# A change to a kernel

A Trainium2 kernel in raw Bass. Each change is traced through the code before it is run; then its result is given, and at the end why.

## The inputs

From the reference program:

~~~python
D_MODEL = 1024
BATCH = 1
SEQ = 512
DEPTH = 2
D_CONV = D_MODEL
CONV_WIDTH = 3
RET_HEADS = 4
RET_QK_DIM = 128
RET_V_DIM = 256
RET_QK = RET_HEADS * RET_QK_DIM
RET_V = RET_HEADS * RET_V_DIM
CHUNK = 128
ROPE_BASE = 10000.0
D_FF = 4 * D_MODEL
EPS = 1e-6
MAX_START = 1024
IN_SIZES = (D_CONV, D_CONV, D_CONV, RET_QK, RET_QK, RET_V, RET_V, D_MODEL, D_MODEL)
D_IN = 3 * D_CONV + 2 * RET_QK + 2 * RET_V + 2 * D_MODEL
DEPTH_2 = 1
GRID_W = 64
CTX_LEN = 256
N_MIXERS = 2
N_MOD = 6
NORM_EPS = 1e-6
NA_HEADS = 16
NA_HEAD_DIM = D_MODEL // NA_HEADS
NA_WIN_H = 8
NA_WIN_W = 16
HY_FILTER_WIDTH = 64
HY_EMB_DIM = 33
HY_BANDS = (HY_EMB_DIM - 1) // 2
HY_SHORT_WIDTH = 3
HY_DECAY_TARGET = 1e-2
HY_SHORT_DECAY_PCT = 0.3
HY_LONG_DECAY_PCT = 1.5
D_FF_2 = 2816
FFN_CONV_WIDTH = 3
_drawn_inputs = setup_inputs
def setup_inputs(seed=0):
    out = dict(first_inputs(seed))
    for name, value in second_inputs(seed + 1).items():
        if name != "x":
            out[name + "_2"] = value
    return out
def setup_inputs(seed=0):
    import zlib
    import numpy as np
    out = dict(_drawn_inputs(seed))
    spreads = {}
    factors = {'ret_norm': 6.576,
     'norm_final': 2.727,
     'l0_norm1_2': 7.842,
     'l0_na_q_gain_2': 8.0,
     'l0_na_k_gain_2': 8.0,
     'l0_na_rpb_2': 8.0,
     'l0_ffn_conv_b_2': 31.567,
     'l0_norm2_2': 8.0}
    for name, (base, spread) in spreads.items():
        noise = np.random.default_rng([zlib.crc32(name.encode()), seed]).standard_normal(out[name].shape)
        drawn = base * np.exp(spread * noise) if base else spread * noise
        out[name] = __import__('jax').numpy.asarray(drawn.astype(out[name].dtype))
    for name, factor in factors.items():
        out[name] = (out[name] * factor).astype(out[name].dtype)
    return out
~~~

## The kernel

This version passes the check below. Parts that the changes do not touch are left out, as marked.

~~~python
from contextlib import ExitStack
import numpy as np
import concourse.bass as bass
from concourse import mybir
F32 = mybir.dt.float32
F32R = mybir.dt.float32r
I32 = mybir.dt.int32
ACT = mybir.ActivationFunctionType
ALU = mybir.AluOpType
AX_X = mybir.AxisListType.X
P = 128
D = 1024
DT = D // P
S = 512
# ... lines 15 to 40 left out
JOB_FF = JOB_O + O_JOBS
FF_GROUP_JOBS = 2 * DT
LAYER_JOBS = JOB_FF + FF_GROUPS * FF_GROUP_JOBS
# ... lines 44 to 66 left out
NH, HD = 16, 64
# ... lines 68 to 89 left out
OWN_V = [[(VA, slice(0, 64)), (VC, slice(0, P))], [(VC, slice(0, P)), (VE, slice(64, P))]]
FAST = ((0, 1), (0, 2), (0, 3), (1, 1), (1, 2))
FAST_JOBS = {L * LAYER_JOBS + JOB_FF + g * FF_GROUP_JOBS + 2 * j: (L, g, j)
             for L, g in FAST for j in range(DT // 2)}
PAIR_OF = {n: i for i, n in enumerate(sorted(FAST_JOBS))}
# ... lines 95 to 97 left out
PIECES = ("A11", "S3", "S2", "S4", "A12", "S1", "A22")
PLACE = {"A11": 0, "S3": 1, "S2": 2, "S4": 3, "A12": 4, "S1": 6, "A22": 7}
# ... lines 100 to 144 left out
def build(nc, x, ctx_in, weights, mod_weights, params, positions, decay, key_mask, rpb, block_ones, ident, out):
# ... lines 146 to 149 left out
    with ctx:
# ... lines 151 to 244 left out
        ps = ctx.enter_context(nc.psum_tensor("ps", [P, 8, 512], F32))
# ... lines 246 to 252 left out
        SUM_OF_BANK = {"S3": 5, "S4": 5, "S2": 6, "S1": 6}
# ... lines 254 to 327 left out
        item_ready = {kind: sem(f"item_{kind}_ready") for kind in ("kc", "k", "q")}
        vt_ready = sem("vt_ready")
        v_mm = sem("v_mm")
        v_ready = sem("v_ready")
        bias_cleared = sem("bias_cleared")
        bias_ready = sem("bias_ready")
        s_ready = sem("s_ready")
        min_ready = sem("min_ready")
        exp_ready = sem("exp_ready")
        inv_ready = sem("inv_ready")
        prob_ready = sem("prob_ready")
        turned = sem("turned")
        pt_ready = sem("pt_ready")
        weighed = sem("weighed")
        o_split = sem("o_split")
        piece_summed = {piece: sem(f"{piece}_summed") for piece in ("S1", "S2", "S3", "S4")}
        piece_high = {piece: sem(f"{piece}_high") for piece in PIECES if piece != "A22"}
        piece_low = {piece: sem(f"{piece}_low") for piece in PIECES if piece != "A22"}
        piece_used = {piece: sem(f"{piece}_used") for piece in PIECES if piece != "S4"}
        first_copied = sem("first_copied")
        second_kept = sem("second_kept")
        third_kept = sem("third_kept")
        c22_added = sem("c22_added")
        c21_added = sem("c21_added")
        diff_ready = sem("diff_ready")
        diff_scaled = sem("diff_scaled")
        t_whole = sem("t_whole")
        t_high = sem("t_high")
        t_ready = sem("t_ready")
        e_squared = sem("e_squared")
        conv_ready = sem("conv_ready")
        out_stored = sem("out_stored")
        by_group = mod[:, :].rearrange("p (g s w) -> p g s w", s=MOD_GROUP, w=2)
        def vector(which, m=0, who=0):
            if who:
                return mod_ctx[:, (which * DT + m) * 2:(which * DT + m) * 2 + 1]
            at_tile = MOD_ORDER.index(which * DT + m)
            return mod[:, at_tile * 2:at_tile * 2 + 1]
        def all_of(which, who=0):
            if who:
                return mod_ctx[:, 2 * which * DT:2 * (which + 1) * DT].rearrange(
                    "p (g s w) -> p g s w", s=MOD_CTX, w=2)[:, :, :, 0]
            if which < 2:
                g = which * DT // MOD_CTX
                return by_group[:, g:g + DT // MOD_CTX, 0:MOD_CTX, 0]
            first = MOD_ORDER.index(which * DT)
            return mod[:, 2 * first:2 * (first + DT)].rearrange("p (g s w) -> p g s w", s=MOD_CTX, w=2)[:, :, :, 0]
        def by_tile(ap, first, count, offset=0):
            return ap[:, offset + 2 * first:offset + 2 * (first + count)].rearrange("p (s w) -> p s w", w=2)[:, :, 0]
        def by_column(ap):
            return ap.rearrange("p (r c) -> p c r", c=GRID_W)
        def g_kept(m):
            return early[:, m, :] if m < EARLY_G else Cf[:, m, :]
        def centered(tile):
            return Cf[:, 6 + tile % 2, :]
        def qk_place(job):
            return (job % 2) * RH + job // 2
        def v_columns(tile):
            return slice(tile // TOK * V_WIDE, (tile // TOK + 1) * V_WIDE)
        def in_columns(ap):
            return ap.rearrange("p (c r) -> p c r", r=GRID_H)
        def job_of(T, kind):
            return ATT_JOB + 3 * T + ("k", "q", "v").index(kind)
        def ctx_values(T):
            return ps[:, CTX_BANK, CTX:2 * CTX] if T else ps[:, OUT_BANK, 0:CTX]
        def ctx_sums(T):
            return ps[:, CTX_BANK, CTX:2 * CTX] if T else ps[:, SUM_BANK, 0:CTX]
        def place(piece, pair):
            return PLACE[piece] + (2 * (pair % 2) if piece == "S4" else 0)
        def raw_of(piece, n):
# ... lines 398 to 404 stand in the diff
            return ap.rearrange("p (a n) -> p a n", n=HALF_T)
        def free_of(engine, piece, n):
            j, i = FAST_JOBS[n][2], PAIR_OF[n]
            if j == 0:
                engine.wait_ge(jobs_done, n + place(piece, i) // 2 + 1)
            elif piece == "S4":
                engine.wait_ge(jobs_done, n + 2)
            else:
                engine.wait_ge(piece_used[piece], i)
        def head_bias(head, kind):
            o = (head % BIAS_SLOTS) * BIAS_LEN + kind * KEYS
            own = bias[:, o:o + KEYS]
            return bass.AP(tensor=own.tensor, offset=own.offset,
                           ap=[list(own.ap[0]), [BIAS_SLOTS * BIAS_LEN - o, 2], [1, KEYS]])
        block = ctx.enter_context(nc.Block())
        @block.sync
        def _(sp):
            for j in range(X_PARTS):
                part, cols = slice(j * X_PART, (j + 1) * X_PART), slice(0, BLK)
                if j == 0:
                    sp.dma_start(X[:, 0, :], x[:, 0, :]).then_inc(first_tile_loaded, 16)
                    sp.dma_start(w_raw[:, 0, 0:V_WIDE], weights[0][:, 0:V_WIDE]).then_inc(first_weights_loaded, 16)
                    part, cols = slice(1, X_PART), slice(V_WIDE, BLK)
                sp.dma_start(X[:, part, :], x[:, part, :]).then_inc(x_loaded[j], 16)
                sp.dma_start(w_raw[:, j, cols], weights[j][:, cols]).then_inc(w_loaded[j], 16)
                if j == 1:
                    sp.dma_start(z_pos[:, :], positions).then_inc(positions_loaded, 16)
            def load_rounds(first, last):
                with sp.Fori(first, last) as i:
                    for q in range(RING):
                        sp.wait_ge(w_lo_ready, i * RING + (q - RING + 1))
                        sp.dma_start(w_raw[:, q, :], weights[i * RING + q]).then_inc(w_loaded[q], 16)
            def load(n):
                before = n - RING
                if before - before % 2 in PAIR_OF:
                    if before % 2 == 0:
                        sp.wait_ge(w_lo_ready, before + 2)
                        sp.wait_ge(piece_summed["S1"], PAIR_OF[before] + 1)
                else:
                    sp.wait_ge(w_lo_ready, before + 1)
                sp.dma_start(w_raw[:, n % RING, :], weights[n]).then_inc(w_loaded[n % RING], 16)
            sp.wait_ge(first_low, 2)
            done = 1
            for L, g in FAST:
                start = (L * LAYER_JOBS + JOB_FF + g * FF_GROUP_JOBS) // RING + 1
                if start > done:
                    load_rounds(done, start)
                for n in range(start * RING, start * RING + DT):
                    load(n)
                done = start + DT // RING
            load_rounds(done, ATT_ROUND)
            def load_reach(head):
                if head + 2 < NH:
                    sp.wait_ge(bias_ready, head + 1)
                    sp.dma_start(toeplitz[:, head % 2, :], rpb[head + 2]).then_inc(toep_loaded[head % 2], 16)
            for n in range(ATT_JOB, ATT_JOB + 2 * RING - 1):
                load(n)
            for T in range(TILES):
                n = ATT_JOB + 3 * T + 2 * RING - 1
                load(n)
                load_reach(2 * T)
                load(n + 1)
                load_reach(2 * T + 1)
                load(n + 2)
            load(WO_JOB + 2 * RING - 1)
            load_rounds(WO_ROUND + 2, ROUNDS)
            for m in range(DT):
                if m == DT - 1:
                    sp.wait_ge(last_half, 1)
                    sp.dma_start(out[:, m, 0:S // 2], X[:, m, 0:S // 2]).then_inc(out_stored, 16)
# ... lines 475 to 481 left out
        def _(pool):
            def low(n, q, hi=None, lo=None, first=False):
# ... lines 484 to 486 left out
                for c in range(V_WIDE if first else 0, BLK, LOW_COLS):
                    last = nc.gpsimd.tensor_tensor(lo[:, c:c + LOW_COLS], w_raw[:, q, c:c + LOW_COLS],
# ... lines 489 to 494 left out
            def piece_lows(piece, n):
# ... lines 496 to 498 left out
                if piece == "S2":
# ... lines 500 to 504 left out
                for c in range(0, V_WIDE, LOW_COLS):
                    last = nc.gpsimd.tensor_tensor(set_lo[:, s, c:c + LOW_COLS], whole[:, c:c + LOW_COLS],
# ... lines 507 to 513 left out
            for L in range(DEPTH):
# ... lines 515 to 525 left out
                for g in range(FF_GROUPS):
# ... lines 527 to 530 left out
                    for piece in ("A11", "S2", "A12", "S4", "A22"):
                        piece_lows(piece, n)
                    for j in range(DT // 2):
                        m = n + 2 * j
                        if j:
                            piece_lows("S1", m)
# ... lines 537 to 544 left out
            def head_biases(head):
# ... lines 546 to 551 left out
                for kind in range(3):
# ... lines 553 to 555 left out
                    last = nc.gpsimd.tensor_tensor(
# ... lines 557 to 576 left out
        def _(pe):
            def product(dst, w, xs, start, stop, joined=False):
                for a, (l, r) in enumerate(((0, 0), (0, 1), (1, 0))):
# ... lines 580 to 609 left out
            def fast_pair(n, part):
# ... lines 611 to 620 left out
                elif part == 7:
                    quarter("S3", n, c21, T(T3), start=True)
                elif part == 6:
                    pe.wait_ge(first_copied, i + 1)
                    quarter("S2", n, c12, T(T2))
# ... lines 626 to 628 left out
                elif part == 5:
                    pe.wait_ge(second_kept, i + 1)
                    quarter("S1", n, c12, T(T1))
# ... lines 632 to 637 left out
            def turn_mod(L, g):
# ... lines 639 to 645 left out
                for s, src in enumerate(summed):
# ... lines 647 to 771 left out
            for L in range(DEPTH):
# ... lines 773 to 791 left out
                for g in range(FF_GROUPS):
# ... lines 793 to 795 left out
                    if (L, g) in FAST:
# ... lines 797 to 799 left out
                        for j, m in enumerate(pairs):
# ... lines 801 to 845 left out
            def dense(T, kind, first, last):
                n = job_of(T, kind)
                if first == 0:
                    pe.wait_ge(w_lo_ready, n + 1)
                    if kind == "k" and T:
                        pe.wait_ge(sq_ready["q"], T)
                    if kind == "q" and T:
                        pe.wait_ge(vt_ready, 2 * T)
                    if kind == "v":
                        pe.wait_ge(sq_ready["k"], T + 1)
                for k in range(first, last):
                    if T == 0 and kind == "k":
                        pe.wait_ge(tiles_ready, ATT_TILE + (k + 1))
                    mm = product(ps[:, n % 2, :], weight_tiles(n, k), (H_hi[:, k, :], H_lo[:, k, :]),
                                 k == 0, k == DT - 1)
                if last == DT:
                    mm.then_inc(jobs_done, 1)
# ... lines 863 to 872 left out
                    pe.wait_ge(root_ready["kc"], T + 1)
                dst = ctx_values(T) if kind == "v" else ps[:, CTX_BANK, 0:CTX]
                for k in range(DT):
                    if T == 0 and kind == "k":
                        pe.wait_ge(hc_ready, k + 1)
                    mm = product(dst, weight_tiles(n, k), (HC_hi[:, k, :], HC_lo[:, k, :]), k == 0, k == DT - 1)
                mm.then_inc(ctx_mm, 1)
            def head_sums(T, kind):
                pe.wait_ge(sq_ready[kind], T + 1)
                if kind == "kc":
                    dst, src = ctx_sums(T), sq_kc
                    pe.wait_ge(vt_ready, 2 * T)
                elif kind == "k":
                    dst, src = ps[:, SUM_BANK, :], sq_k
                    pe.wait_ge(v_ready, 2 * T)
                    if T == 0:
                        pe.wait_ge(root_ready["kc"], 1)
                else:
                    dst, src = ps[:, SUM_BANK, :], sq_q
                    pe.wait_ge(root_ready["k"], T + 1)
                nc.tensor.matmul(dst, block_sb[:, :], src[:, :], start=True, stop=True).then_inc(sum_ready[kind], 1)
            def turn_values(T, part):
                if part == 0:
                    pe.wait_ge(vt_ready, 2 * T + 2)
                    pe.wait_ge(root_ready["q"], T + 1)
                else:
                    pe.wait_ge(v_ready, 2 * T + 1)
                for c, tile in enumerate(range(4) if part == 0 else range(4, 7)):
                    if tile < len(V_STARTS):
                        src = vt[:, V_STARTS[tile]:V_STARTS[tile] + P]
                    else:
                        src = vt_ctx[:, (tile - 5) * P:(tile - 4) * P]
                    mm = nc.tensor.transpose(ps[:, SUM_BANK, c * P:(c + 1) * P], src, ident_sb[:, :])
                mm.then_inc(v_mm, 1)
            def scores(g):
                T, i = divmod(g, STEPS)
                if i == 0:
                    for kind in ("k", "q", "kc"):
                        pe.wait_ge(item_ready[kind], T + 1)
                if g:
                    pe.wait_ge(min_ready, 2 * g)
                step = S - KEY0[i]
                first = (T % 2) * HEAD_KEYS + KEY0[i]
                for a, (l, r) in enumerate(((0, 0), (0, 1), (1, 0))):
                    for head in range(2):
                        rows = slice(HD * head, HD * head + HD)
                        mm = nc.tensor.matmul(
                            ps[:, SCORE_BANKS[head], :], (q_hi, q_lo)[l][rows, T % 2, i * P:(i + 1) * P],
                            (k_hi, k_lo)[r][rows, first:first + 2 * step].rearrange("p (a n) -> p a n", n=step)[:, :, 0:KEYS],
                            start=a == 0, stop=a == 2)
                        if a == 2:
                            mm.then_inc(s_ready, 1)
            def turn(g, head):
                pe.wait_ge(prob_ready, 2 * g + head + 1)
                if 2 * g + head:
                    pe.wait_ge(pt_ready, 2 * g + head)
                for c, at_col in enumerate(CHUNK_COLS[g % STEPS]):
                    mm = nc.tensor.transpose(ps[:, TURN_BANK, c * P:(c + 1) * P], prob[:, head, at_col:at_col + P],
                                             ident_sb[:, :])
                mm.then_inc(turned, 1)
            def weigh(T, side):
                pe.wait_ge(pt_ready, 2 * (STEPS * T + 2 * side + 2))
                if side == 0:
                    pe.wait_ge(v_ready, 2 * T + 2)
                    if T:
                        pe.wait_ge(o_split, T)
                o0 = side * 2 * P
                cols = [slice(HD * head, HD * head + HD) for head in range(2)]
                for c, tile in enumerate((VX0, VX1, SHARED_V[side])):
# ... lines 942 to 952 stand in the diff
                    pe.wait_ge(w_lo_ready, WO_JOB + m + 1)
                    if m == 0:
                        pe.wait_ge(sq_ready["q"], TILES)
                    else:
                        pe.wait_ge(vt_ready, 2 * TILES)
                    if m == 3:
                        pe.wait_ge(v_ready, 2 * TILES)
                for k in range(first, last):
                    pe.wait_ge(o_split, k + 1)
                    mm = product(ps[:, m, :], weight_tiles(WO_JOB + m, k), (B_hi[:, k, :], A_lo[:, k, :]),
                                 k == 0, k == DT - 1)
                if last == DT:
                    mm.then_inc(jobs_done, 1)
            def output_ahead(first, last):
                if first == 0:
                    pe.wait_ge(w_lo_ready, WO_JOB + WO_AHEAD + 1)
                    pe.wait_ge(min_ready, 2 * STEPS * TILES)
                for k in range(first, last):
                    pe.wait_ge(o_split, k + 1)
                    mm = product(ps[:, WO_BANK, :], (wo_hi[:, k * P:(k + 1) * P], wo_lo[:, k * P:(k + 1) * P]),
                                 (B_hi[:, k, :], A_lo[:, k, :]), k == 0, k == DT - 1)
                if last == DT:
                    mm.then_inc(jobs_done, 1)
            def up_shifts(n, k):
                for q in range(2):
                    for part, w in enumerate(weight_tiles(n + q, k)):
                        mm = nc.tensor.matmul(ps[:, SHIFT_BANK + q, 0:2], w, shift_parts[:, k, :],
                                              start=k == 0 and part == 0, stop=k == DT - 1 and part == 1)
                if k == DT - 1:
                    mm.then_inc(shift_mm, 1)
            def pair_job(n, q0, ready, counted, hi, lo):
                pe.wait_ge(w_lo_ready, n + q0 + 2)
                pe.wait_ge(bank_free, n + q0 + 2)
                for k in range(DT):
                    pe.wait_ge(ready, counted + k + 1)
                    for q in range(q0, q0 + 2):
                        mm = product(ps[:, q, :], weight_tiles(n + q, k), (hi[:, k, :], lo[:, k, :]),
                                     k == 0, k == DT - 1)
                        if k == DT - 1:
                            mm.then_inc(jobs_done, 1)
                    if q0 == 0 and k < DT - 1:
                        up_shifts(n, k if k < 6 else 6)
                        if k == 6:
                            up_shifts(n, 7)
                        if k == 1:
                            split_sum(2 * DEPTH + 1, wo_squared, DT)
            def split_sum(v, last, count):
                pe.wait_ge(ss_ready, v + 1)
                nc.tensor.matmul(ps[:, NORM_BANK, :], ones[:, :], E[:, SUMSQ, :], start=True, stop=False)
                pe.wait_ge(last, count)
                nc.tensor.matmul(ps[:, NORM_BANK, :], ones[:, :], E[:, 0, :], start=False,
                                 stop=True).then_inc(ms_ready, 1)
            dense_ctx(0, "k")
            pe.wait_ge(ctx_rt_ready, 1)
            split_sum(2 * DEPTH, sq_done, 2 * DEPTH * DT)
            pe.wait_ge(ss1_ready, 1)
            pe.wait_ge(mod_reduced, DEPTH * FF_GROUPS)
            nc.tensor.matmul(ps[:, TOKEN_BANK, :], ones[:, :], early[:, SUM1, :], start=True,
                             stop=True).then_inc(ms1_ready, 1)
            pe.wait_ge(late_loaded, 16 * LATE)
            dense_ctx(0, "v")
            head_sums(0, "kc")
            dense_ctx(1, "k")
            for k in range(DT):
                dense(0, "k", k, k + 1)
                dense(0, "q", k, k + 1)
            head_sums(0, "k")
            dense(0, "v", 0, DT)
            head_sums(0, "q")
            dense(1, "k", 0, DT)
            turn_values(0, 0)
            dense(1, "q", 0, 2)
            turn_values(0, 1)
            scores(0)
# ... lines 1027 to 1041 stand in the diff
                        if p == 2:
                            dense(after, "k", 2, 4)
                        if p == 3:
                            dense(after, "q", 0, 2)
                    if t == TILES - 2 and p == 2:
                        output(0, 0, 2)
                    if t == TILES - 2 and p == 3:
                        turn_values(T, 1)
                        output(1, 3, 4)
                    if t == TILES - 1 and p == 0:
                        output(2, 0, 2)
                    if t == TILES - 1 and p == 1:
                        output(3, 0, 2)
                    if t == TILES - 1 and p == 2:
                        output(3, 4, 6)
                    if t == TILES - 1 and p == 3:
                        output_ahead(0, 2)
                    turn(g, 1)
                    if g + 1 < TILES * STEPS:
                        scores(g + 1)
                    if t == TILES - 1 and p == 3:
                        output_ahead(2, 3)
                    if p % 2:
# ... lines 1065 to 1071 stand in the diff
                            dense(T, "v", 0, 3)
                            if t == 1:
                                head_sums(T, "q")
                        if p == 1:
                            dense(T, "v", 5, DT)
                        if p == 2:
                            turn_values(T, 0)
                    if after < TILES:
                        if p == 1:
                            dense(after, "k", 0, 2)
                        if p == 2:
                            dense_ctx(after, "k")
                            dense(after, "k", 4, 6)
                            turn_values(T, 1)
                            dense(after, "k", 6, DT)
                        if p == 3:
                            head_sums(after, "kc")
                            head_sums(after, "k")
                            dense(after, "q", 2, 5)
                    if t == TILES - 2 and p == 2:
                        output(0, 2, 6)
                        output(1, 0, 3)
                    if t == TILES - 2 and p == 3:
                        output(1, 4, 6)
                    if t == TILES - 1 and p == 0:
                        output(2, 2, 6)
                    if t == TILES - 1 and p == 1:
                        output(3, 2, 4)
                    if t == TILES - 1 and p == 2:
                        for m in range(WO_AHEAD):
                            output(m, 6, 7)
            output_ahead(3, 5)
            for m in range(WO_AHEAD):
                output(m, 7, DT)
            output_ahead(5, DT)
            pe.wait_ge(w_lo_ready, WO_JOB + WO_AHEAD + 2)
            pe.wait_ge(bank_free, WO_JOB + WO_AHEAD + 2)
            for k in range(DT):
                mm = product(ps[:, 1, :], (w5_hi[:, k * P:(k + 1) * P], w5_lo[:, k * P:(k + 1) * P]),
                             (B_hi[:, k, :], A_lo[:, k, :]), k == 0, k == DT - 1)
            mm.then_inc(jobs_done, 1)
            for m in range(WO_AHEAD + 2, DT):
                job(WO_JOB + m, m % RING, B_hi, A_lo, None)
            n, tile = FF2_ROUND * RING, ATT_TILE + 2 * DT
            for g, kt in enumerate(FF2_GROUPS):
                hi, lo = ((A_hi, A_lo), (B_hi, B_lo))[g % 2]
                if g == 0:
                    pe.wait_ge(w_lo_ready, n + 2)
                    pe.wait_ge(shift_split, 1)
                    pair_job(n, 0, wo_parts, 0, C_hi, C_lo)
                    pair_job(n, 2, tiles_ready, ATT_TILE + DT, H_hi, H_lo)
                    jobs(n + RING, 2 * kt - RING, H_hi, H_lo, None)
                else:
                    jobs(n, 2 * kt, H_hi, H_lo, None)
                jobs(n + 2 * kt, DT, hi, lo, tile, kt)
                n += 2 * kt + DT
                tile += kt
        @block.scalar
        def _(act):
            act.dma_start(par[:, :], params).then_inc(par_loaded, 16)
            act.wait_ge(ones_set, 1)
            nc.scalar.activation(warm[:, :], ones[:, 0:1], ACT.Copy)
            def ahead(r, q):
                s = (q + RING - 1) % RING
                m = r if q == 0 else r + 1
                if isinstance(m, int) and m >= ROUNDS:
                    return
                act.wait_ge(w_loaded[s], (m + 1) * 16)
                act.wait_ge(jobs_done, m * RING + (s + 1))
# ... lines 1141 to 1187 left out
            def piece_highs(piece, n):
# ... lines 1189 to 1195 left out
                else:
                    act.wait_ge(piece_summed[piece], i + 1)
                    if FAST_JOBS[n][2]:
# ... lines 1199 to 1209 left out
            def keep_second(n):
                i = PAIR_OF[n]
                act.wait_ge(piece_used["S2"], i + 1)
# ... lines 1213 to 1215 left out
            def keep_third(n):
                i = PAIR_OF[n]
                act.wait_ge(piece_used["S3"], i + 1)
# ... lines 1219 to 1221 left out
            def squares_of(n, t):
                i, m = PAIR_OF[n], 2 * FAST_JOBS[n][2] + t
# ... lines 1224 to 1226 left out
            def block_high(n, last_pair=None):
# ... lines 1228 to 1231 left out
                else:
                    act.wait_ge(piece_used["S3"], PAIR_OF[last_pair] + 1)
# ... lines 1234 to 1237 left out
            def fast_up(L, g, n0):
                for j in range(DT // 2):
# ... lines 1240 to 1242 left out
                    if j:
                        piece_highs("S1", n)
# ... lines 1245 to 1247 left out
                    if more:
                        piece_highs("S3", n + 2)
# ... lines 1250 to 1260 left out
                    if more:
                        piece_highs("S2", n + 2)
# ... lines 1263 to 1272 left out
            def down_high(n0, m, L, g):
                if m + 3 < DT:
                    block_high(n0 + m + 3)
                elif (L, g + 1) in FAST:
                    first = n0 + DT
                    for piece in (("A11", "S3"), ("S2", "S4"), ("A12",))[m - 5]:
                        piece_highs(piece, first)
                    if m == DT - 1:
                        piece_highs("S1", first)
# ... lines 1282 to 1440 left out
            for side in range(2):
                act.dma_start(toeplitz[:, side, :], rpb[side]).then_inc(toep_loaded[side], 16)
# ... lines 1443 to 1557 left out
            for g, kt in enumerate(FF2_GROUPS):
# ... lines 1559 to 1589 left out
        def _(dve):
# ... lines 1591 to 1624 left out
            def finish_last(m):
# ... lines 1626 to 1631 left out
                if m:
                    last = V.tensor_tensor(early[:, SUM1, :], early[:, SUM1, :], early[:, SQUARES1[m % 2], :], ALU.add)
# ... lines 1634 to 1717 left out
            for L in range(DEPTH):
# ... lines 1719 to 1862 left out
                    add_to_stream(r + (JOB_O + m) // RING, m // RING, m % RING)
                    if m:
                        finish_stream(2 * L + 1, m - 1, gain)
                finish_stream(2 * L + 1, DT - 1, gain).then_inc(ss_ready, 1)
                invert_root(2 * L + 1)
                def ctx_block(m):
                    V.scalar_tensor_tensor(out=HC_lo_f[:, m, :], in0=ctx_sb[:, m, :], scalar=gains[:, DT + m:DT + m + 1],
                                           in1=ctx_root[:, :], op0=ALU.mult, op1=ALU.mult).then_inc(hc_scaled, 1)
                    if m:
                        ctx_low(m - 1)
                def ctx_low(m):
                    dve.wait_ge(hc_high, m + 1)
                    V.scalar_tensor_tensor(out=HC_lo[:, m, :], in0=HC_lo_f[:, m, :], scalar=vector(SH1, m, 1),
                                           in1=HC_hi[:, m, :].bitcast(F32), op0=ALU.add,
                                           op1=ALU.subtract).then_inc(hc_ready, 1)
                def t_diffs():
                    V.tensor_tensor(T_lo_f[:, T1, :, :], X[:, 0:HALF_K, HALF_T:S], X[:, 0:HALF_K, 0:HALF_T],
                                    ALU.subtract).then_inc(diff_ready, 1)
                def t_sums(t):
                    dve.wait_ge(diff_scaled, 2 * L + (1 if t == T3 else 2))
                    fence()
                    half = slice(0, HALF_T) if t == T4 else slice(HALF_T, S)
                    for k in range(HALF_K):
                        last = V.scalar_tensor_tensor(out=T_lo_f[:, t, k, :], in0=X[:, HALF_K + k, half],
                                                      scalar=column(PAR_NORM2 + HALF_K + k, L),
                                                      in1=T_lo_f[:, {T3: T3, T2: T1, T4: T2}[t], k, :],
                                                      op0=ALU.mult, op1=ALU.subtract)
                    last.then_inc(t_whole, 1)
                def t_lows(t):
                    dve.wait_ge(t_high, 4 * L + (2, 3, 1, 4)[t])
                    V.tensor_tensor(T_lo[:, t, :, :], T_lo_f[:, t, :, :], T_hi[:, t, :, :].bitcast(F32),
                                    ALU.subtract).then_inc(t_ready, 1)
                def t_step(s):
                    if s == 0:
                        t_diffs()
                    elif s == 2:
                        t_sums(T3)
                    elif s == 4:
                        t_sums(T2)
                    elif s == 6:
                        t_sums(T4)
                def ff_up(rg, hi, lo, lo_f, context=False, opening=False):
                    with dve.Fori(0, 1 if context or opening else DT // RING) as i:
                        for s in range(DT if context or opening else RING):
                            if opening:
                                t_step(s)
                            q, m = s % RING, i * RING + s
                            if context and s == 2:
                                dve.wait_ge(ctx_squared, 1)
                                V.tensor_reduce(ctx_sum[:, :], ctx_sq[:, :, :].rearrange("p k t -> p t k"), AX_X,
                                                ALU.add).then_inc(ctx_ss_ready, 1)
                            if context and s == 5:
                                dve.wait_ge(ctx_rt_ready, 1)
                                V.reciprocal(ctx_root[:, :], ctx_root[:, :])
                                fence()
                            if context and s >= 6:
                                ctx_block(s - 6)
                            job_done(rg + i + s // RING, q)
                            V.tensor_tensor(E[:, q % 2, :], ps[:, q, :], rstd[:, :], ALU.mult).then_inc(bank_free, 1)
                            fence()
                            V.scalar_tensor_tensor(out=lo_f[:, m, :], in0=E[:, q % 2, :], scalar=0.0, in1=E[:, q % 2, :],
                                                   op0=ALU.max, op1=ALU.mult)
                            split(lo_f[:, m, :], hi[:, m, :], lo[:, m, :])
                def sum_of(piece, n):
                    i = PAIR_OF[n]
                    s = place(piece, i)
                    a11, a12 = (w_raw[:, n % RING, h * V_WIDE:(h + 1) * V_WIDE] for h in range(2))
                    a21, a22 = (w_raw[:, (n + 1) % RING, h * V_WIDE:(h + 1) * V_WIDE] for h in range(2))
                    if piece == "S3":
# ... lines 1932 to 1938 stand in the diff
                                "S1": (a21, a22, ALU.add)}[piece]
                    V.tensor_tensor(sum_place(piece, n), a, b, op).then_inc(piece_summed[piece], 1)
                def sum_low(piece, n):
                    i = PAIR_OF[n]
                    s = place(piece, i)
                    dve.wait_ge(piece_high[piece], i + 1)
                    V.tensor_tensor(set_lo[:, s, :], sum_place(piece, n), set_hi[:, s, :].bitcast(F32),
                                    ALU.subtract).then_inc(piece_low[piece], 1)
                def add_c22(n):
                    i = PAIR_OF[n]
                    dve.wait_ge(third_kept, i + 1)
                    dve.wait_ge(piece_used["S1"], i + 1)
                    V.tensor_tensor(second_out[:, HALF_T:S], ps[:, n % RING + 1, 0:HALF_T], kept[:, 1, :],
                                    ALU.add).then_inc(c22_added, 1)
                def second_of(n):
                    i = PAIR_OF[n]
                    dve.wait_ge(piece_used["A22"], i + 1)
                    V.tensor_tensor(second_out[:, 0:HALF_T], ps[:, THIRD_BANK[i % 2], 0:HALF_T], kept[:, 0, :],
                                    ALU.add).then_inc(c21_added, 1)
                    fence()
                    if i:
                        dve.wait_ge(e_squared, 2 * i - 1)
                    V.scalar_tensor_tensor(out=E[:, 1, :], in0=second_out[:, :], scalar=0.0, in1=rstd[:, :],
                                           op0=ALU.max, op1=ALU.mult).then_inc(bank_free, 1)
                def first_of(n):
                    q = n % RING
                    dve.wait_ge(jobs_done, n + 2 + RING)
                    if PAIR_OF[n]:
                        dve.wait_ge(e_squared, 2 * PAIR_OF[n])
                    V.scalar_tensor_tensor(out=halves(E[:, 0, :]), in0=ps[:, q:q + 2, 0:HALF_T],
                                           scalar=0.0, in1=halves(rstd[:, :]), op0=ALU.max,
                                           op1=ALU.mult).then_inc(bank_free, 1)
                def fast_low(n, t):
                    m = 2 * FAST_JOBS[n][2] + t
                    dve.wait_ge(e_squared, 2 * PAIR_OF[n] + 2 - t)
                    V.tensor_tensor(A_lo[:, m, :], Alf[:, m, :], A_hi[:, m, :].bitcast(F32),
                                    ALU.subtract).then_inc(tiles_ready, 1)
                def fast_up(n0):
                    for j in range(DT // 2):
                        n = n0 + 2 * j
                        more = j + 1 < DT // 2
                        if j:
                            add_c22(n - 2)
                            sum_of("S1", n)
                        if more:
                            sum_of("S3", n + 2)
# ... lines 1985 to 1992 stand in the diff
                            first_of(n - 2)
                            fast_low(n - 2, 1)
                            fast_low(n - 2, 0)
                        if more:
                            sum_low("S4", n + 2)
                    last = n0 + DT - 2
                    add_c22(last)
                    second_of(last)
                    first_of(last)
                    fast_low(last, 1)
                    fast_low(last, 0)
                def first_pair(n, m):
                    if m == 4:
                        sum_of("S3", n)
                    elif m == 5:
                        sum_of("S2", n)
                        sum_of("S4", n)
                        sum_low("S3", n)
                    elif m == 7:
                        sum_of("S1", n)
                        sum_low("S1", n)
                def mod_step(g, k):
                    if k == 0:
                        dve.wait_ge(mod_loaded, (L * FF_GROUPS + g + 1) * 16)
                    sums = [(0, MOD_GROUP, mod_w[:, :, 0:P])]
                    if L == 0:
                        sums.insert(0, (1, MOD_CTX, ctx_acc[:, :, :]))
                    for who, tiles, acc in sums:
                        if k == 0:
                            step = V.tensor_scalar(acc, mod_w[:, 0:tiles, 0:P], cond[:, 0, who:who + 1], None, ALU.mult)
                            fence()
                        else:
                            step = V.scalar_tensor_tensor(out=acc, in0=mod_w[:, 0:tiles, k * P:(k + 1) * P],
                                                          scalar=cond[:, k, who:who + 1], in1=acc,
                                                          op0=ALU.mult, op1=ALU.add)
                    return step
                def mod_reduce(g):
                    dve.wait_ge(mod_used, L * FF_GROUPS + g + 2)
                    first = (L * FF_GROUPS + g) * MOD_GROUP
                    reduced = V.tensor_reduce(by_tile(mod, first, MOD_GROUP), mod_turns[:, 0:MOD_GROUP, :], AX_X, ALU.add)
                    if L == 0:
                        reduced = V.tensor_reduce(by_tile(mod_ctx, g * MOD_CTX, MOD_CTX),
                                                  mod_turns[:, MOD_GROUP:MOD_GROUP + MOD_CTX, :], AX_X, ALU.add)
                    reduced.then_inc(mod_reduced, 1)
                def ff_down(rg, g):
                    last_group = g == FF_GROUPS - 1
                    gain = lambda m: column(PAR_NORM1 + m, L + 1)
                    for m in range(DT):
                        for k in mod_steps(L, g)[m]:
                            step = mod_step(g, k)
                            if k == DT - 1:
                                step.then_inc(mod_summed, 1)
                            else:
                                fence()
                        if m == mod_turn(L, g) + 1:
                            mod_reduce(g)
                        add_to_stream(rg + m // RING, m // RING, m % RING)
                        if g == 0 and 0 < m < 5:
                            t_lows((T3, T1, T2, T4)[m - 1])
                        if (L, g + 1) in FAST:
                            first_pair((rg + DT // RING) * RING, m)
                        if not last_group:
                            fence()
                        elif L == DEPTH - 1:
                            if m < 6:
                                ctx_block(2 + m)
                            if m == 6:
                                ctx_low(DT - 1)
                            if m:
# ... lines 2062 to 2232 left out
            def wo_part(m):
# ... lines 2234 to 2239 left out
                if 0 < m < DT - 1:
                    last = V.tensor_tensor(E[:, SUMSQ, :], E[:, SUMSQ, :], E[:, SQUARES[m % 2], :], ALU.add)
# ... lines 2242 to 2265 left out
            for g, kt in enumerate(FF2_GROUPS):
# ... lines 2267 to 2323 left out
    both = lambda *parts: np.stack(parts, 1).reshape(-1, P, D)
# ... lines 2325 to 2409 left out
~~~

## The check

Each version is built for the chip and then run in the instruction-level simulator with its race detector on. The run must end, and the outputs must be finite and agree with the reference within bounds. A version can fail by a data race, a semaphore race, a deadlock, NaN or inf, wrong values, a read of memory that it has not written, or a refusal by the build. The simulator fills memory that was never written with NaN and refuses most reads of bytes that still belong to an earlier tile.

## Change 1, to the kernel above

~~~diff
--- before.py
+++ after.py
@@ -398,7 +398,7 @@
             block, half = {"A11": (0, 0), "A12": (0, 1), "A22": (1, 1)}[piece]
             return w_raw[:, (n + block) % RING, half * V_WIDE:(half + 1) * V_WIDE]
         def sum_place(piece, n):
-            if FAST_JOBS[n][2] == 0 or piece == "S1":
+            if FAST_JOBS[n][2] == 0 or piece in ("S1", "S3"):
                 return set_lo_f[:, place(piece, PAIR_OF[n]), :]
             return ps[:, SUM_OF_BANK[piece], :]
         def halves(ap):
@@ -942,11 +942,12 @@
                     for head in range(2):
                         nc.tensor.matmul(ps[cols[head], OUT_BANK, o0:o0 + 2 * P], v_sb[:, T % 2, tile, cols[head]],
                                          pt[:, head, c, :, :].rearrange("p t n -> p (t n)"), start=c == 0, stop=False)
-                for t, (tile, rows) in enumerate(OWN_V[side]):
+                for a, t in enumerate((1, 0) if side == 0 else (0, 1)):
+                    tile, rows = OWN_V[side][t]
                     for head in range(2):
                         mm = nc.tensor.matmul(ps[cols[head], OUT_BANK, o0 + t * P:o0 + (t + 1) * P],
                                               v_sb[rows, T % 2, tile, cols[head]], pt[rows, head, 3, t, :],
-                                              start=False, stop=t == 1)
+                                              start=False, stop=a == 1)
                 mm.then_inc(weighed, 1)
             def output(m, first, last):
                 if first == 0:
@@ -1027,15 +1028,17 @@
             dense(1, "q", 2, 3)
             head_sums(1, "kc")
             head_sums(1, "k")
-            dense(1, "q", 3, 5)
+            dense(1, "q", 3, 7)
             for t in range(TILES):
                 T, after = t + 1, t + 2
                 for p in range(STEPS):
                     g = STEPS * t + p
                     turn(g, 0)
                     if T < TILES:
-                        if p == 0:
+                        if p == 0 and t:
                             dense(T, "q", 5, 7)
+                        if p == 0 and t == 0:
+                            dense(T, "q", 7, DT)
                         if p == 1:
                             dense(T, "v", 3, 5)
                     if after < TILES:
@@ -1065,7 +1068,8 @@
                         weigh(t, p // 2)
                     if T < TILES:
                         if p == 0:
-                            dense(T, "q", 7, DT)
+                            if t:
+                                dense(T, "q", 7, DT)
                             dense_ctx(T, "v")
                             if t != 1:
                                 head_sums(T, "q")
@@ -1932,7 +1936,7 @@
                         for b in range(n, n + 2):
                             dve.wait_ge(w_loaded[b % RING], (b // RING + 1) * 16)
                     fence()
-                    if FAST_JOBS[n][2] == 0 or piece == "S1":
+                    if FAST_JOBS[n][2] == 0 or piece in ("S1", "S3"):
                         free_of(dve, piece, n)
                     a, b, op = {"S3": (a11, a21, ALU.subtract), "S2": (a22, sum_place("S3", n), ALU.subtract),
                                 "S4": (a12, sum_place("S2", n), ALU.subtract),
@@ -1985,8 +1989,8 @@
                         if j:
                             second_of(n - 2)
                         if more:
+                            sum_of("S2", n + 2)
                             sum_low("S3", n + 2)
-                            sum_of("S2", n + 2)
                             sum_low("S2", n + 2)
                             sum_of("S4", n + 2)
                         if j:
~~~

### Trace

1. Hunks in order.
 - `sum_place`: for pairs with j > 0 the S3 sum moves from PSUM bank 5 to `set_lo_f[:, 1, :]`, the slot that later holds S3's low part.
 - `weigh`: the two own-tile products per side are reordered (side 0: t = 1 then t = 0), and `stop` follows the new order. It touches OUT_BANK, `v_sb`, `pt`, `weighed`.
 - Before the tile loop, `dense(1, "q", 3, 5)` becomes `3, 7`. At t = 0, p = 0 the call becomes `7, DT`.
 - After `turn(g, 1)`, `dense(T, "q", 7, DT)` runs only for t > 0.
 - `sum_of`: S3 now calls `free_of` for every j.
 - DVE `fast_up`: `sum_of("S2", n + 2)` moves in front of `sum_low("S3", n + 2)`.

2. S3's place and users. For j = 0 the sum already sat in `set_lo_f` slot 1; now j = 1..3 do too. Slots are A11 0, S3 1, S2 2, S4 3 or 5, A12 4, S1 6, A22 7, so among the pieces slot 1 belongs to S3 alone. The previous occupant is the low part of the preceding pair's S3, read by PE. `free_of` takes its else branch: `engine.wait_ge(piece_used[piece], i)`. For pair index i, a count of i means that pairs 0..i-1 have used S3. `piece_used` is built for every piece except S4, so S3 has the semaphore. With i = 1, the wait of 1 is for pair 0's product. The overwrite of slot 1 is ordered after PE's read.

3. Who reads the sum from its new place? `sum_low` uses `sum_place(piece, n)` as in0 and S2 uses `sum_place("S3", n)`; both follow the move. The source expression in ACT's `piece_highs` is among lines 1199 to 1209, left out. Its printed part waits `piece_summed[piece]`, and the same function handles j = 0 and S1, whose sums are already in `set_lo_f`. No printed line shows a hard-coded bank.

4. Is the sum destroyed before S2 reads it? `sum_low("S3")` writes `set_lo[:, 1, :]`, now the bytes of the sum itself. With the old order, S2 would have subtracted a low part. The new order is `sum_of("S2")`, then `sum_low("S3")`. S2's `fence()` precedes its read, so S3's write has completed by then. S2 computes a22 − S3 with the whole sum. The value is right.

5. Is the in-place overwrite ordered after S2's read? Both are DVE instructions, with no `fence()` between them; `sum_low` waits only `piece_high["S3"]`, which does not depend on S2. `first_pair` has `sum_of("S4")`, with its fence, between S2 and S3's low, so this exact adjacency is new. The hazard is write after read on one engine. The Trainium skill's VectorE page calls that queue strict FIFO, says a next op normally starts only after the pipe empties, and measures stale data for reads after writes. Here the later write follows the earlier op's reads. Two instructions can overlap when not held, but the second op's outputs still come after its own reads, which come after the first op's reads. No corruption follows. Whether the detector demands a wait for this is not shown; some risk stays.

6. ACT's read of the sum against the overwrite: `dve.wait_ge(piece_high[piece], i + 1)` stands before the write. ACT signals it after its high part is made. Closed. The sum of the next pair waits for PE's use, which itself needs that high part.

7. Banks 5 and 6. Bank 5 now holds only S4 for j > 0. Pair n+2's S4 write follows pair n's `sum_low("S4")`, which waited ACT's high, and `sum_of` fences. Bank 6 holds S2, whose write follows pair n's `sum_low("S2")` in the same way. Moving S2 earlier than S3's low changes neither.

8. Does the new DVE wait close a cycle? At j = 1, n = n0+2: `add_c22(n0)` waits for S1 used by pair 0, then S1(n0+2) is summed, then S3(n0+4) waits until PE has used S3 of pair n0+2. DVE still owes `second_of(n0)` and `first_of(n0)`. Does PE need those before S3 of pair n0+2? That product goes into c21, and `THIRD_BANK[i % 2]` alternates, so pair n0's c21 lies in the other bank. Its main banks are n % 4 and the next, whose previous user is pair n0−2, not n0. Its S3 low was produced one DVE iteration earlier. S1(n0+2), which PE may need later, is summed before the wait. The printed part 7 has no wait of its own, while parts 6 and 5 wait on `first_copied` and `second_kept`. PE's order and the waits in `quarter` are left out, as is ACT's middle section, so a hidden dependence cannot be excluded. The printed lines give no cycle.

9. Middle and last trips. At j = 2 the same distances hold one pair further on. At j = 3 `more` is false: no S3 or S2 is issued, and `second_of`, `first_of` run as before. The j = 0 sums come from `first_pair` with `jobs_done >= n + 0 + 1`, unchanged. SP's reload of `w_raw` waits `piece_summed["S1"]` of the old pair; S2 and S4 of that pair precede its S1 on DVE in both versions, so raw weights are not overwritten early.

10. `weigh`. Side 0: t = 1 is (VC, all rows) to columns o0+128..o0+256, then t = 0 is (VA, rows 0:64) to o0..o0+128. Side 1 keeps 0 then 1. Tile, rows, `pt[rows, head, 3, t, :]` and destination are all indexed by the same t. Every column was written by the c = 0 product with start, and these use `start=False`, so accumulation into disjoint halves commutes. Is the stop on another half harmful? Before, the t = 0 half carried no stop either; `last_mm` has no hardware effect by the PSUM page. `weighed` rides on the last issued matmul, and matmuls complete in order by the TensorE page. The row sets 0:64 and 0:128 share the low array rows, as they did before. Closed.

11. `dense(1, "q")`. The calls are 0–2, 2–3, 3–7, then 7–8 at t = 0, p = 0: each k once, start at k = 0, stop at 7, one `jobs_done`. For t = 1 the split remains 0–2, 2–5, 5–7, 7–8. The bank is n % 2 and was acquired at first = 0 through `vt_ready` or other printed waits, so added k steps need no new bank. H tiles were all read by `dense(0, "k")`. Earlier completion of q does not change the order of job increments: the next job, `dense(1, "v", 0, 3)`, still follows. `head_sums(1, "q")` still comes after the final q product, waiting `sq_ready["q"] >= 2`. ACT and DVE can consume q earlier. Closed.

12. Weighing. The attention edits keep indices and counts. The riskiest new access is the in-place S3 low over the sum S2 has just read; DVE program order, with S2 moved in front, closes the value question, and `free_of` with `piece_used["S3"]` closes the PE side. Left over are a detector stricter than engine order and an unseen PE or ACT dependence on `second_of`. A pass is forecast, with a race ahead of a deadlock as the alternative.

Verdict before the run: it passes the check (chance of passing: 72 in 100).

### Result

The version passed the check. It also gave the right result on a Trainium2 chip.

## Why change 1 passed

A near version failed with a data race:

~~~text
PsumBankConflict: PSUM bank conflict (core 0): Activation READ(ps) and the earlier DVE READ(ps) both use PSUM bank 5, partitions 0-31, and nothing orders them: the earlier instruction is DVE instruction #446 and engine Activation is only synchronized with DVE instructions through #445.
Prior Instruction I-16412 : DVE TensorTensor out=[dt.float32@ps_set+3072:[[4096, 128], [1, 512]]] in=[dt.float32@w_raw_66_set+3584:[[4096, 128], [1, 512]], dt.float32@ps_set+2560:[[4096, 128], [1, 512]]] op=AluOpType.subtract  update:S[S2_summed]++1
[cut]
~~~

From that version to this one:

~~~diff
--- before.py
+++ after.py
@@ -399,5 +399,5 @@
             return w_raw[:, (n + block) % RING, half * V_WIDE:(half + 1) * V_WIDE]
         def sum_place(piece, n):
-            if FAST_JOBS[n][2] == 0 or piece == "S1":
+            if FAST_JOBS[n][2] == 0 or piece in ("S1", "S3"):
                 return set_lo_f[:, place(piece, PAIR_OF[n]), :]
             return ps[:, SUM_OF_BANK[piece], :]
@@ -1937,5 +1937,5 @@
                             dve.wait_ge(w_loaded[b % RING], (b // RING + 1) * 16)
                     fence()
-                    if FAST_JOBS[n][2] == 0 or piece == "S1":
+                    if FAST_JOBS[n][2] == 0 or piece in ("S1", "S3"):
                         free_of(dve, piece, n)
                     a, b, op = {"S3": (a11, a21, ALU.subtract), "S2": (a22, sum_place("S3", n), ALU.subtract),
~~~

The place most easily broken is the DVE line `sum_of("S2", n + 2)`, moved in front of `sum_low("S3", n + 2)`. S2's sum reads S3's whole sum. In the old order, `dve.wait_ge(piece_high[piece], i + 1)` in S3's `sum_low` came before that read, so the scalar engine's high-part read was already over. After the move, both readers wait only for S3's sum.

The near version still kept that sum at `ps[:, SUM_OF_BANK[piece], :]`, bank 5. Its message names the DVE subtract that updates `S2_summed`, with input `ps_set+2560`, which is 5 × 512. The scalar engine was ordered only through #445. Its instruction is not printed; likely it is the S3 read in `piece_highs`. The rule, from the message and the PSUM page: two engines may not access one bank and quadrant at once, reads included.

Here `piece in ("S1", "S3")` places the sum in `set_lo_f`, in SBUF, where that bank rule does not apply. Two things then keep the slot right. S2 comes before `sum_low` in the DVE program, which gives S2 the whole sum in this run, though no `fence()` or wait orders its read before the overwrite, and `sum_low` waits for the high part. The widened `free_of` condition makes the next pair's S3 wait for `piece_used["S3"]`, so the slot is not rewritten under the tensor engine's read.

The trace in hindsight. The forecast was right, but the trace closed the slot's risks (steps 2, 4, 6) and never named the bank 5 conflict that the move creates without the relocation. Step 7 treats the banks' writes and omits S2's earlier read of S3.

Step 5, "VectorE page calls that queue strict FIFO": the TensorE and PSUM pages say that.

Step 9, "The j = 0 sums come from `first_pair` with `jobs_done >= n + 0 + 1`": n + 1 holds for S3 only; S2 and S4 wait for n + 2, S1 for n + 4.

Steps 3 and 8 rested on left-out scalar and tensor engine lines, step 4 on the unprinted `fence`. The simulator pass settles step 5's detector doubt and step 8's deadlock doubt for the simulated run; the chip run gave the right result.

To carry over. When a DVE read of a PSUM sum is moved ahead of the wait that ordered it after another engine's read, check that bank for two unordered readers; if the sum moves to SBUF instead, check the slot's previous reader and its in-place overwrite.
